# A change to a kernel

A Trainium2 kernel in Tile for eight cores. Each change is traced through the code before it is run; then its result is given, and at the end why.

## The inputs

From the reference program:

~~~python
D_MODEL = 1024
BATCH = 1
SEQ = 1024
DEPTH = 2
CHUNK = 64
Q_BLOCK = 128
EPS = 1e-6
A_HEADS = D_MODEL // 128
A_HEAD_DIM = 64
A_V_DIM = 2 * A_HEAD_DIM
B_HEAD_DIM = 64
B_Q_HEADS = D_MODEL // B_HEAD_DIM
B_KV_HEADS = 4
B_GROUP = B_Q_HEADS // B_KV_HEADS
WINDOW = 128
WINDOW_CHUNKS = WINDOW // CHUNK
D_FF = 4 * D_MODEL
N_A = (DEPTH + 1) // 2
N_B = DEPTH - N_A
kernel_name = "yoco_diffattn_swa_sink_alibi_trunk"
_drawn_inputs = setup_float32
def setup_float32(seed: int = 0) -> dict:
    key = jax.random.key(0)
    ks = jax.random.split(key, 24)
    f32 = jnp.float32
    res_scale = (2.0 * DEPTH) ** -0.5
    def nrm(k, shape, scale):
        return jax.random.normal(k, shape, f32) * scale
    def gain(k, shape):
        return 1.0 + 0.05 * jax.random.normal(k, shape, f32)
    a_qkv_out = 2 * A_HEADS * 2 * A_HEAD_DIM + A_HEADS * A_V_DIM
    return {
        "x": jax.random.normal(ks[0], (BATCH, SEQ, D_MODEL), f32),
        "attn_norm_g": gain(ks[1], (DEPTH, D_MODEL)),
        "mlp_norm_g": gain(ks[2], (DEPTH, D_MODEL)),
        "a_w_qkv": nrm(ks[3], (N_A, D_MODEL, a_qkv_out), D_MODEL ** -0.5),
        "a_q_norm_g": gain(ks[4], (N_A, A_HEAD_DIM)),
        "a_k_norm_g": gain(ks[5], (N_A, A_HEAD_DIM)),
        "a_lambda_q1": nrm(ks[6], (N_A, A_HEAD_DIM), 0.1),
        "a_lambda_k1": nrm(ks[7], (N_A, A_HEAD_DIM), 0.1),
        "a_lambda_q2": nrm(ks[8], (N_A, A_HEAD_DIM), 0.1),
        "a_lambda_k2": nrm(ks[9], (N_A, A_HEAD_DIM), 0.1),
        "a_subln_g": gain(ks[10], (N_A, A_V_DIM)),
        "a_w_o": nrm(ks[11], (N_A, A_HEADS * A_V_DIM, D_MODEL), (A_HEADS * A_V_DIM) ** -0.5 * res_scale),
        "kv_norm_g": gain(ks[12], (D_MODEL,)),
        "w_kv": nrm(ks[13], (D_MODEL, 2 * B_KV_HEADS * B_HEAD_DIM), D_MODEL ** -0.5),
        "kv_k_norm_g": gain(ks[14], (B_HEAD_DIM,)),
        "b_w_q": nrm(ks[15], (N_B, D_MODEL, B_Q_HEADS * B_HEAD_DIM), D_MODEL ** -0.5),
        "b_q_norm_g": gain(ks[16], (N_B, B_HEAD_DIM)),
        "b_sinks": nrm(ks[17], (N_B, B_Q_HEADS), 1.0),
        "b_w_o": nrm(ks[18], (N_B, B_Q_HEADS * B_HEAD_DIM, D_MODEL), (B_Q_HEADS * B_HEAD_DIM) ** -0.5 * res_scale),
        "mlp_w_up": nrm(ks[19], (DEPTH, D_MODEL, D_FF), D_MODEL ** -0.5),
        "mlp_w_down": nrm(ks[20], (DEPTH, D_FF, D_MODEL), D_FF ** -0.5 * res_scale),
    }
def setup_float32(seed=0):
    import zlib
    import numpy as np
    out = dict(_drawn_inputs(seed))
    spreads = {}
    factors = {'a_q_norm_g': 3.183,
     'a_k_norm_g': 2.784,
     'a_lambda_q1': 5.37,
     'a_lambda_k2': 8.0,
     'kv_norm_g': 7.11,
     'kv_k_norm_g': 8.0,
     'b_q_norm_g': 8.0,
     'b_sinks': 8.0}
    for name, (base, spread) in spreads.items():
        noise = np.random.default_rng([zlib.crc32(name.encode()), seed]).standard_normal(out[name].shape)
        drawn = base * np.exp(spread * noise) if base else spread * noise
        out[name] = __import__('jax').numpy.asarray(drawn.astype(out[name].dtype))
    for name, factor in factors.items():
        out[name] = (out[name] * factor).astype(out[name].dtype)
    return out
def setup_inputs():
    return {k: jnp.asarray(v).astype(jnp.bfloat16) for k, v in setup_float32(0).items()}
~~~

## The kernel

This version passes the check below.

~~~python
import contextlib
import math
import numpy as np
import concourse.bass as bass
from concourse import mybir
from concourse.kernels.custom_comms.operand import DstId, remote_transfer
from concourse.libnrt import PhysicalAddress, get_dma_mask_from_physical, logical_to_physical_core_id
BF = mybir.dt.bfloat16
FH = mybir.dt.float16
F32 = mybir.dt.float32
AF = mybir.ActivationFunctionType
ALU = mybir.AluOpType
AX = mybir.AxisListType
G8 = [list(range(8))]
EPS = 1e-6
NEG = -1e30
NB = 9
def input_shard_spec():
    return {}
def kernel(tc, ins, outs):
    nc = tc.nc
    out = outs[0]
    es = contextlib.ExitStack()
    with es:
        cst = es.enter_context(tc.sbuf_pool(name="cst", bufs=1))
        wp = es.enter_context(tc.sbuf_pool(name="wp", bufs=NB))
        ps = es.enter_context(tc.psum_pool(name="ps", bufs=4))
        pbig = es.enter_context(tc.psum_pool(name="pbig", bufs=2))
        act = es.enter_context(tc.sbuf_pool(name="act", bufs=1))
        def sm(dt=F32):
            return ps.tile([128, 512 if dt == F32 else 1024], dt, name="sm")
        def big():
            return pbig.tile([128, 1024], F32, name="big")
        pid = nc.sync.partition_id()
        x = ins["x"]
        pt_cm = tc.sbuf_pool(name="ptA", bufs=2)
        pa_cm = tc.sbuf_pool(name="pa", bufs=1)
        pa = pa_cm.__enter__()
        nc.scalar.preload_act_table_set("natural_log_exp_and_others")
        xr = pa.tile([128, 8, 1024], BF, name="xr")
        wq3 = pa.tile([128, 8, 3, 128], BF, name="wq3")
        wsrc = ins["a_w_qkv"][0].rearrange("(k p) c -> p k c", p=128)
        def ldx(t):
            nc.sync.dma_start(out=xr[:, t, :], in_=x[0, t * 128:(t + 1) * 128, :])
        ident_np = np.eye(128, dtype=np.float32)
        dA = np.abs(np.arange(1024)[None, :] - 896 - np.arange(128)[:, None]).astype(np.float16)
        rr_ = np.arange(128) % 64
        dB = np.abs(64 + rr_[:, None] - np.arange(128)[None, :]).astype(np.float32)
        blk = np.zeros((128, 130), np.float32)
        blk[:64, :64] = 1
        blk[64:, 64:128] = 1
        blk[:64, 128] = 1
        blk[64:, 129] = 1
        cf = np.concatenate([ident_np, dB, blk], axis=1).astype(np.float32)
        t_cf = nc.inline_tensor(cf, name="t_cf")
        t_da = nc.inline_tensor(dA, name="t_da")
        pc = np.zeros((8, 128, 2), np.float32)
        for c in range(8):
            pc[c, :, 0] = 2.0 ** -(c + 1)
        pc[0, :64, 1] = 1e30
        t_pc = nc.inline_tensor(pc, name="t_pc")
        cfs = cst.tile([128, 386], F32, name="cfs")
        das = pa.tile([128, 1024], FH, name="das")
        pcs = cst.tile([128, 2], F32, name="pcs")
        graw = pa.tile([48, 128], BF, name="graw")
        ldx(0)
        nc.scalar.dma_start(out=cfs[:], in_=t_cf[:, :])
        ldx(1)
        dq = nc.scalar
        dq.dma_start(out=graw[0:16, :], in_=ins["attn_norm_g"].rearrange("l (t p) -> (l t) p", p=128))
        dq.dma_start(out=graw[16:32, :], in_=ins["mlp_norm_g"].rearrange("l (t p) -> (l t) p", p=128))
        dq.dma_start(out=graw[32:40, :], in_=ins["kv_norm_g"].rearrange("(t p) -> t p", p=128))
        for r, nm in enumerate(["a_q_norm_g", "a_k_norm_g", "b_q_norm_g"]):
            src = ins[nm][0:1, :]
            dq.dma_start(out=graw[40 + r:41 + r, :].rearrange("o (h d) -> o h d", h=2), in_=src.unsqueeze(1).to_broadcast((1, 2, 64)))
        dq.dma_start(out=graw[43:44, :].rearrange("o (h d) -> o h d", h=2),
                     in_=ins["kv_k_norm_g"].rearrange("(o d) -> o d", o=1).unsqueeze(1).to_broadcast((1, 2, 64)))
        dq.dma_start(out=graw[44:45, :], in_=ins["a_subln_g"][0:1, :])
        for j in range(2):
            nc.sync.dma_start(out=wq3[:, :, j, :], in_=wsrc[:, :, bass.ds(pid * 128 + j * 1024, 128)])
        ldx(2)
        ldx(3)
        nc.sync.dma_start(out=wq3[:, :, 2, :], in_=wsrc[:, :, bass.ds(pid * 128 + 2 * 1024, 128)])
        nc.sync.dma_start(out=pcs[:], in_=t_pc[bass.ds(pid, 1), :, :].rearrange("o p c -> p (o c)"))
        dq.dma_start(out=das[:], in_=t_da[:, :])
        for t in range(4, 8):
            ldx(t)
        xo = cst.tile([128, 1024], BF, name="xo")
        nc.sync.dma_start(out=xo[:], in_=x[0, bass.ds(pid * 128, 128), :])
        dq = nc.gpsimd
        lamr = cst.tile([128, 4, 64], BF, name="lamr")
        for j, nm in enumerate(["a_lambda_q1", "a_lambda_k1", "a_lambda_q2", "a_lambda_k2"]):
            dq.dma_start(out=lamr[:, j, :], in_=ins[nm][0:1, :].to_broadcast((128, 64)))
        sinkb = cst.tile([128, 16], BF, name="sinkb")
        dq.dma_start(out=sinkb[:], in_=ins["b_sinks"][0:1, :].to_broadcast((128, 16)))
        chunks = []
        wo_a = ins["a_w_o"][0].rearrange("(h p) c -> p h c", p=128)
        wo_b = ins["b_w_o"][0].rearrange("(h p) c -> p h c", p=128)
        wkv = ins["w_kv"].rearrange("(k p) c -> p k c", p=128)
        wqb = ins["b_w_q"][0].rearrange("(k p) c -> p k c", p=128)
        ups = [ins["mlp_w_up"][l].rearrange("(k p) c -> p k c", p=128) for l in range(2)]
        dns = [ins["mlp_w_down"][l].rearrange("(k p) c -> p k c", p=128) for l in range(2)]
        idx = {}
        def add(name, src, n):
            idx[name] = len(chunks)
            chunks.append((src, n))
        half = pid % 2
        for j in range(2):
            add(("woa", j), wo_a[:, 4 * j:4 * j + 4, :], (4, 1024))
        for l in range(2):
            for j in range(4):
                add(("up", l, j), ups[l][:, :, bass.ds(half * 2048 + 512 * j, 512)], (8, 512))
            for j in range(4):
                add(("dn", l, j), dns[l][:, bass.ds(half * 16 + 4 * j, 4), :], (4, 1024))
            if l == 0:
                add(("kv", 0), wkv[:, :, :], (8, 512))
                for j in range(2):
                    add(("q", j), wqb[:, :, 512 * j:512 * j + 512], (8, 512))
                for j in range(2):
                    add(("wob", j), wo_b[:, 4 * j:4 * j + 4, :], (4, 1024))
        loaded = {}
        nxt = [0]
        def prefetch(n=1):
            for _ in range(n):
                i = nxt[0]
                if i >= len(chunks):
                    return
                src, (a, b) = chunks[i]
                t = wp.tile([128, 4096], BF, name="w")
                v = t[:].rearrange("p (a b) -> p a b", a=a)
                nc.sync.dma_start(out=v[:, :a // 2, :], in_=src[:, :a // 2, :])
                nc.sync.dma_start(out=v[:, a // 2:, :], in_=src[:, a // 2:, :])
                loaded[i] = v
                nxt[0] += 1
        def W(name):
            return loaded[idx[name]]
        prefetch(NB)
        idb = cst.tile([128, 128], BF, name="idb")
        nc.vector.tensor_copy(idb[:], cfs[:, 0:128])
        idh = cst.tile([128, 128], FH, name="idh")
        nc.vector.tensor_copy(idh[:], cfs[:, 0:128])
        idf = cfs[:, 0:128]
        blkb = cst.tile([128, 130], BF, name="blkb")
        nc.vector.tensor_copy(blkb[:], cfs[:, 256:386])
        ones = cst.tile([128, 128], BF, name="ones")
        nc.vector.memset(ones[:], 1.0)
        epsm = cst.tile([128, 128], BF, name="epsm")
        nc.vector.memset(epsm[:], 64 * EPS / 1024)
        epst = cst.tile([128, 2], F32, name="epst")
        nc.vector.memset(epst[:, 0:1], EPS)
        nc.vector.memset(epst[:, 1:2], EPS * EPS)
        ep1, ep2 = epst[:, 0:1], epst[:, 1:2]
        pt = pt_cm.__enter__()
        xT = pa.tile([128, 8, 1024], BF, name="xT")
        ssx = pa.tile([128, 8], F32, name="ssx")
        rsx = pa.tile([128, 8], F32, name="rsx")
        Gd = pa.tile([128, 8, 128], BF, name="Gd")
        qh = pa.tile([128, 1024], FH, name="qh")
        kh = pa.tile([128, 1024], FH, name="kh")
        V = pa.tile([128, 8, 128], FH, name="V")
        osend = pa.tile([128, 8, 128], FH, name="osend")
        mx = pa.tile([128, 16], F32, name="mx")
        nmx = pa.tile([128, 16], F32, name="nmx")
        sme = pa.tile([128, 16], F32, name="sme")
        rs = pa.tile([128, 16], F32, name="rs")
        def rsqrt_row(dst, src, n, scale, bias):
            t = pt.tile([128, 512], F32, name="ln")
            nc.scalar.activation(t[:, :n], src, AF.Ln, bias=bias, scale=scale)
            nc.scalar.activation(dst, t[:, :n], AF.Exp, scale=-0.5)
        oT_ps = {}
        st_e, st_w, later = {}, {}, []
        GR = [(2, 4), (4, 8), (0, 2)]
        def att_S(i):
            n = (i + 1) * 128
            e = []
            both = big() if i < 4 else None
            for c in range(2):
                S = both[:, 512 * c:512 * c + 512] if i < 4 else big()
                for kb in range(0, n, 512):
                    w = min(512, n - kb)
                    nc.tensor.matmul(S[:, kb:kb + w], lhsT=qh[64 * c:64 * c + 64, i * 128:(i + 1) * 128],
                                     rhs=kh[64 * c:64 * c + 64, kb:kb + w], start=True, stop=True)
                L = pt.tile([128, 1024], F32, name="L")
                col = 2 * i + c
                nc.vector.tensor_tensor_reduce(L[:, :n], S[:, :n], TA[:, 896 - 128 * i:1024], 1.0, 3e38,
                                               ALU.add, ALU.min, mx[:, col:col + 1])
                E = pt.tile([128, 1024], FH, name="E%d" % c)
                nc.scalar.activation(E[:, :n], L[:, :n], AF.Exp, bias=mx[:, col:col + 1], scale=-1.0,
                                     accum_out=sme[:, col:col + 1])
                e.append(E)
            st_e[i] = e
        def att_B(i):
            e = st_e.pop(i)
            dg = pt.tile([128, 2, 128], FH, name="dg")
            nc.vector.reciprocal(rs[:, 2 * i:2 * i + 2], sme[:, 2 * i:2 * i + 2])
            nc.vector.tensor_scalar(dg[:, 0, :], idh[:], rs[:, 2 * i:2 * i + 1], None, ALU.mult)
            nc.vector.tensor_scalar(dg[:, 1, :], idh[:], rs[:, 2 * i + 1:2 * i + 2], nlam[:], ALU.mult, ALU.mult)
            wT = pt.tile([128, 8, 128], FH, name="wT")
            for j0 in range(0, i + 1, 4):
                p = sm()
                m = min(4, i + 1 - j0)
                for j in range(j0, j0 + m):
                    o_ = p[:, (j - j0) * 128:(j - j0 + 1) * 128]
                    nc.tensor.matmul(o_, lhsT=e[0][:, j * 128:(j + 1) * 128], rhs=dg[:, 0, :], start=True, stop=False)
                    nc.tensor.matmul(o_, lhsT=e[1][:, j * 128:(j + 1) * 128], rhs=dg[:, 1, :], start=False, stop=True)
                dst = wT[:, j0:j0 + m, :].rearrange("p a b -> p (a b)")
                if j0 == 0:
                    nc.scalar.copy(dst, p[:, :m * 128])
                else:
                    nc.vector.tensor_copy(dst, p[:, :m * 128])
            st_w[i] = wT
        def att_C(i):
            wT = st_w.pop(i)
            for gi, (a, b) in enumerate(GR):
                if a <= i < b:
                    break
            if gi not in oT_ps:
                oT_ps[gi] = (sm(), [])
            po, done = oT_ps[gi]
            done.append(i)
            o_ = po[:, (i - a) * 128:(i - a + 1) * 128]
            for j in range(i + 1):
                nc.tensor.matmul(o_, lhsT=V[:, j, :], rhs=wT[:, j, :], start=(j == 0), stop=(j == i))
            if len(done) == b - a:
                w = (b - a) * 128
                sq = pt.tile([128, 512], BF, name="sq")
                nc.scalar.activation(sq[:, :w], po[:, :w], AF.Square)
                def fin_o():
                    p2 = sm()
                    nc.tensor.matmul(p2[:, :w], lhsT=ones[:], rhs=sq[:, :w], start=True, stop=True)
                    rr = pt.tile([128, 512], F32, name="rr")
                    rsqrt_row(rr[:, :w], p2[:, :w], w, 1.0 / 128, ep1)
                    nc.vector.scalar_tensor_tensor(osend[:, a:b, :].rearrange("p a b -> p (a b)"), po[:, :w], gk[:, 2:3], rr[:, :w], ALU.mult, ALU.mult)
                later.append(fin_o)
        def flush():
            for f in later:
                f()
            del later[:]
        def ssq(t, eng):
            if eng == 0:
                junk = pt.tile([128, 1024], BF, name="junk")
                nc.scalar.activation(junk[:], xr[:, t, :], AF.Square, accum_out=ssx[:, t:t + 1])
            else:
                junk = pt.tile([128, 1024], BF, name="junk")
                nc.vector.tensor_tensor_reduce(junk[:], xr[:, t, :], xr[:, t, :], 1.0, 0.0, ALU.mult, ALU.add, ssx[:, t:t + 1])
            nc.gpsimd.tensor_scalar(Gd[:, t, :], idf, ssx[:, t:t + 1], 1.0, ALU.mult, ALU.mult)
        def xpair(t0, engs):
            p = pbig.tile([128, 2048], BF, name="big")
            for t in (t0, t0 + 1):
                h = (t - t0) * 1024
                for k in range(8):
                    nc.tensor.transpose(p[:, h + k * 128:h + (k + 1) * 128], xr[:, t, k * 128:(k + 1) * 128], idb[:])
                nc.vector.tensor_copy(xT[:, :, t * 128:(t + 1) * 128], p[:, h:h + 1024].rearrange("p (a b) -> p a b", a=8))
                ssq(t, engs[t - t0])
        def proj_mm(hf, nm):
            sl = slice(hf * 512, hf * 512 + 512)
            p = sm()
            for k in range(8):
                nc.tensor.matmul(p[:], lhsT=wqs[:, k, nm, :], rhs=xT[:, k, sl], start=(k == 0), stop=(k == 7))
            sq = pt.tile([128, 512], BF, name="sq")
            nc.scalar.activation(sq[:], p[:], AF.Square)
            return p, sq
        def proj_norm(hf, nm, p, sq):
            sl = slice(hf * 512, hf * 512 + 512)
            p2 = sm()
            nc.tensor.matmul(p2[:], lhsT=blkb[:, 0:128], rhs=sq[:], start=True, stop=False)
            nc.tensor.matmul(p2[:], lhsT=epsm[:], rhs=Gd[:, 4 * hf:4 * hf + 4, :].rearrange("p a b -> p (a b)"), start=False, stop=True)
            rr = pt.tile([128, 512], F32, name="rr")
            rsqrt_row(rr[:], p2[:], 512, 1.0 / 64, ep2)
            if nm == 0:
                nc.vector.tensor_tensor(qh[:, sl], p[:], rr[:], ALU.mult)
            else:
                nc.vector.scalar_tensor_tensor(kh[:, sl], p[:], gk[:, 0:1], rr[:], ALU.mult, ALU.mult)
        def proj_v(hf):
            rsqrt_row(rsx[:, 4 * hf:4 * hf + 4], ssx[:, 4 * hf:4 * hf + 4], 4, 1.0 / 1024, ep1)
            p = sm()
            for t in range(4):
                for k in range(8):
                    nc.tensor.matmul(p[:, t * 128:(t + 1) * 128], lhsT=xT[:, k, hf * 512 + t * 128:hf * 512 + (t + 1) * 128],
                                     rhs=wqs[:, k, 2, :], start=(k == 0), stop=(k == 7))
            nc.vector.tensor_tensor(V[:, 4 * hf:4 * hf + 4, :], p[:].rearrange("p (a b) -> p a b", a=4),
                                    rsx[:, 4 * hf:4 * hf + 4].unsqueeze(2).to_broadcast((128, 4, 128)), ALU.mult)
        xpair(0, (0, 0))
        pg = sm(BF)
        nc.tensor.transpose(pg[:, 0:45], graw[0:45, :], idb[0:45, 0:45])
        g = cst.tile([128, 48], F32, name="g")
        nc.vector.tensor_copy(g[:, 0:45], pg[:, 0:45])
        gA0, gA1, gM = g[:, 0:8], g[:, 8:16], [g[:, 16:24], g[:, 24:32]]
        gKV = g[:, 32:40]
        gk = cst.tile([128, 4], F32, name="gk")
        nc.vector.scalar_tensor_tensor(gk[:, 0:1], g[:, 40:41], -0.125, g[:, 41:42], ALU.mult, ALU.mult)
        nc.vector.scalar_tensor_tensor(gk[:, 1:2], g[:, 42:43], 0.125, g[:, 43:44], ALU.mult, ALU.mult)
        nc.vector.tensor_scalar(gk[:, 2:3], g[:, 44:45], 0.8, None, ALU.mult)
        TA = pa.tile([128, 1024], F32, name="TA")
        nc.vector.tensor_scalar(TA[:], das[:], pcs[:, 0:1], None, ALU.mult)
        nc.vector.memset(TA[0:64, 960:1024], -NEG)
        lt = cst.tile([128, 64], F32, name="lt")
        ls = cst.tile([128, 4], F32, name="ls")
        for j in range(2):
            nc.vector.tensor_tensor_reduce(lt[:], lamr[:, 2 * j, :], lamr[:, 2 * j + 1, :], 1.0, 0.0,
                                           ALU.mult, ALU.add, ls[:, j:j + 1])
        nc.scalar.activation(ls[:, 2:4], ls[:, 0:2], AF.Exp)
        nlam = cst.tile([128, 1], F32, name="nlam")
        nc.vector.scalar_tensor_tensor(nlam[:], ls[:, 3:4], -0.2, ls[:, 2:3], ALU.add, ALU.subtract)
        sink = cst.tile([128, 16], F32, name="sink")
        nc.vector.tensor_copy(sink[:], sinkb[:])
        wqs = pa.tile([128, 8, 3, 128], FH, name="wqs")
        for k in range(8):
            nc.vector.tensor_scalar(wqs[:, k, 0:2, :], wq3[:, k, 0:2, :], gA0[:, k:k + 1], None, ALU.mult)
        xpair(2, (0, 0))
        for k in range(8):
            nc.vector.tensor_scalar(wqs[:, k, 2, :], wq3[:, k, 2, :], gA0[:, k:k + 1], None, ALU.mult)
        q0 = proj_mm(0, 0)
        k0 = proj_mm(0, 1)
        xpair(4, (0, 1))
        proj_norm(0, 0, *q0)
        proj_norm(0, 1, *k0)
        xpair(6, (0, 1))
        proj_v(0)
        order = [3, 2, 7, 6, 5, 4, 1, 0]
        att_S(3)
        q1 = proj_mm(1, 0)
        k1 = proj_mm(1, 1)
        att_S(2)
        proj_norm(1, 0, *q1)
        att_B(3)
        proj_norm(1, 1, *k1)
        proj_v(1)
        for n in range(8):
            if n:
                att_B(order[n])
            flush()
            if n + 2 < 8:
                att_S(order[n + 2])
            att_C(order[n])
        flush()
        xoT = act.tile([128, 8, 128], BF, name="xoT")
        p = sm(BF)
        for k in range(8):
            nc.tensor.transpose(p[:, k * 128:(k + 1) * 128], xo[:, k * 128:(k + 1) * 128], idb[:])
        nc.vector.tensor_copy(xoT[:].rearrange("p a b -> p (a b)"), p[:])
        oall = act.tile([128, 8, 128], FH, name="oall")
        with tc.collective(replica_groups=G8, shared_outs=[oall[:]], sems=1) as cc:
            (r,) = cc.sems
            cc.remote_dma_broadcast_einops(oall[:], osend[:], remote_sem=r, rearrange="R p S f -> S p R f")
            cc.wait_inc(r, 16, acquire=[oall[:]])
        pt_cm.__exit__(None, None, None)
        pa_cm.__exit__(None, None, None)
        pt = es.enter_context(tc.sbuf_pool(name="ptB", bufs=2))
        mid = es.enter_context(tc.sbuf_pool(name="mid", bufs=1))
        hp = [mid.tile([128, 8, 128], FH, name="hp%d" % l) for l in range(2)]
        rp = [mid.tile([128, 128], F32, name="rp%d" % l) for l in range(2)]
        pr_ = [mid.tile([128, 1024], FH, name="pr%d" % l) for l in range(2)]
        khal = mid.tile([128, 4, 64], FH, name="khal")
        vw = [mid.tile([128, 256], FH, name="vw%d" % c) for c in range(2)]
        every = [mid.tile([128, 8, 256], BF, name="every%d" % n) for n in range(4)]
        cc = es.enter_context(tc.collective(
            replica_groups=G8, sems=12,
            shared_outs=[t[:] for t in hp + rp + pr_ + every] + [khal[:], vw[0][:]]))
        sem = iter(cc.sems)
        def pair_send(dst, src):
            r = next(sem)
            for arm in tc.SwitchCoreId([mybir.EngineType.Pool], n=128):
                me = arm.pa.phys
                to = me ^ 1
                pa_ = PhysicalAddress.from_phys(to)
                cc.remote_dma_fused([remote_transfer(
                    dst_ids=[DstId(rid=pa_.rid, pnc=pa_.pnc)], dma_engine_mask=get_dma_mask_from_physical(me, to),
                    remote_sem=r.sem, src=src, dst=dst)])
            cc.wait_inc(r, 16, acquire=[dst])
        def next_send(dst, src):
            r = next(sem)
            for arm in tc.SwitchCoreId([mybir.EngineType.Pool], n=256):
                lg = arm.logical % 128
                node = arm.node_id_4 & 1
                me = arm.pa.phys
                to = logical_to_physical_core_id(lg - lg % 8 + (lg + 1) % 8, node, trn_type="TRN2")
                pa_ = PhysicalAddress.from_phys(to)
                free = get_dma_mask_from_physical(me, to)
                m = sum(1 << e for e in [e for e in range(16) if free >> e & 1][:8])
                cc.remote_dma_fused([remote_transfer(
                    dst_ids=[DstId(rid=pa_.rid, pnc=pa_.pnc)], dma_engine_mask=m,
                    remote_sem=r.sem, src=src, dst=dst)])
            cc.wait_inc(r, 8, acquire=[dst])
        def fl(t):
            return t.rearrange("p a b -> p (a b)")
        def out_proj(rhs, names, res, dst):
            for q in range(2):
                p = sm()
                for j in range(4):
                    for h in range(8):
                        w = W(names[h // 4])
                        c = (4 * q + j) * 128
                        nc.tensor.matmul(p[:, j * 128:(j + 1) * 128], lhsT=w[:, h % 4, c:c + 128], rhs=rhs[:, h, :],
                                         start=(h == 0), stop=(h == 7))
                nc.vector.tensor_tensor(fl(dst[:, 4 * q:4 * q + 4, :]), p[:], fl(res[:, 4 * q:4 * q + 4, :]), ALU.add)
        def scaled(dst, src, gcol):
            for j in range(8):
                e = nc.gpsimd if j in (2, 5, 7) else nc.vector
                e.tensor_scalar(dst[:, j, :], src[:, j, :], gcol[:, j:j + 1], 1.0, ALU.mult, ALU.mult)
        def sumsq(src):
            sq = mid.tile([128, 8, 128], BF, name="sqx")
            for q in range(2):
                nc.scalar.activation(sq[:, 4 * q:4 * q + 4, :], src[:, 4 * q:4 * q + 4, :], AF.Square)
            return sq
        def rstd_bcast(sq, name):
            p = sm()
            for j in range(8):
                nc.tensor.matmul(p[:, 0:128], lhsT=ones[:], rhs=sq[:, j, :], start=(j == 0), stop=(j == 7))
            rr = mid.tile([128, 128], F32, name=name)
            rsqrt_row(rr[:], p[:, 0:128], 128, 1.0 / 1024, ep1)
            return rr
        def mlp_up(l, xin):
            h = mid.tile([128, 8, 128], FH, name="hT")
            scaled(h, xin, gM[l])
            pair_send(hp[l][:], h[:])
            rr = rstd_bcast(sumsq(xin), "rrm")
            pair_send(rp[l][:], rr[:])
            us = [mid.tile([128, 16, 128], FH, name="u%d" % s_) for s_ in range(2)]
            for j, s_ in ((0, 0), (1, 0), (0, 1), (1, 1), (2, 0), (2, 1), (3, 0), (3, 1)):
                hh, ri = ((h, rr), (hp[l], rp[l]))[s_]
                w = W(("up", l, j))
                p = sm()
                for f in range(4):
                    for k in range(8):
                        nc.tensor.matmul(p[:, f * 128:(f + 1) * 128], lhsT=w[:, k, f * 128:(f + 1) * 128], rhs=hh[:, k, :],
                                         start=(k == 0), stop=(k == 7))
                if s_:
                    prefetch()
                rl = pt.tile([128, 4, 128], FH, name="rl")
                nc.vector.scalar_tensor_tensor(rl[:], p[:].rearrange("p (a b) -> p a b", a=4), 0.0,
                                               ri[:].unsqueeze(1).to_broadcast((128, 4, 128)), ALU.max, ALU.mult)
                nc.scalar.activation(us[s_][:, 4 * j:4 * j + 4, :], rl[:], AF.Square)
            return us
        x1 = mid.tile([128, 8, 128], F32, name="x1")
        out_proj(oall, [("woa", 0), ("woa", 1)], xoT, x1)
        us = mlp_up(0, x1)
        ps_ = mid.tile([128, 1024], FH, name="ps_")
        tsum = mid.tile([128, 1024], F32, name="tsum")
        def down_T(u, last):
            pd = big()
            for j in range(4):
                w = W(("dn", 0, j))
                for c, kk in ([(c, kk) for kk in range(4) for c in range(8)] if j < 3 else
                              [(c, kk) for c in range(8) for kk in range(4)]):
                    st = j == 0 and kk == 0
                    nc.tensor.matmul(pd[:, c * 128:(c + 1) * 128], lhsT=w[:, kk, c * 128:(c + 1) * 128], rhs=u[:, 4 * j + kk, :],
                                     start=st and c % 4 == 0, stop=(j == 3 and kk == 3), skip_group_check=True)
                if last:
                    prefetch()
            return pd
        pd = down_T(us[1], False)
        nc.vector.tensor_copy(ps_[:, 0:512], pd[:, 0:512])
        nc.scalar.copy(ps_[:, 512:1024], pd[:, 512:1024])
        pair_send(pr_[0][:], ps_[:])
        pd = down_T(us[0], True)
        nc.vector.tensor_tensor(tsum[:], fl(x1[:]), pr_[0][:], ALU.add)
        x2 = mid.tile([128, 8, 128], F32, name="x2")
        for q in range(2):
            nc.vector.tensor_tensor(fl(x2[:, 4 * q:4 * q + 4, :]), pd[:, 512 * q:512 * q + 512], tsum[:, 512 * q:512 * q + 512], ALU.add)
        mid_b = tc.sbuf_pool(name="midb", bufs=1)
        mb = mid_b.__enter__()
        Bt = mb.tile([128, 16, 128], F32, name="Bt")
        dBm = mb.tile([128, 128], F32, name="dBm")
        nc.vector.tensor_copy(dBm[:], cfs[:, 128:256])
        nc.vector.tensor_scalar(dBm[:, 0:64], dBm[:, 0:64], pcs[:, 1:2], None, ALU.add)
        for h in range(16):
            nc.vector.tensor_scalar(Bt[:, h, :], dBm[:], -float(2.0 ** (-0.5 * (h + 1))), None, ALU.mult)
        hkv = mb.tile([128, 8, 128], FH, name="hkv")
        scaled(hkv, x2, gKV)
        sq2 = sumsq(x2)
        hq = mb.tile([128, 8, 128], FH, name="hq")
        scaled(hq, x2, gA1)
        rr2 = rstd_bcast(sq2, "rr2")
        pc1 = sm()
        for j in range(8):
            nc.tensor.matmul(pc1[:, 0:1], lhsT=sq2[:, j, :], rhs=ones[:, 0:1], start=(j == 0), stop=(j == 7))
        rc2 = mid.tile([128, 1], F32, name="rc2")
        rsqrt_row(rc2[:], pc1[:, 0:1], 1, 1.0 / 1024, ep1)
        wk = W(("kv", 0))
        pk = sm()
        for gh in range(4):
            for k in range(8):
                for d in range(2):
                    nc.tensor.matmul(pk[64 * d:64 * d + 64, gh * 128:(gh + 1) * 128], lhsT=wk[:, k, gh * 64:gh * 64 + 64],
                                     rhs=hkv[:, k, :], start=(k == 0), stop=(k == 7), skip_group_check=True)
        kb = mb.tile([128, 512], F32, name="kb")
        bc4 = rr2[:].unsqueeze(1).to_broadcast((128, 4, 128))
        nc.vector.tensor_tensor(kb[:].rearrange("p (a b) -> p a b", a=4), pk[:].rearrange("p (a b) -> p a b", a=4), bc4, ALU.mult)
        sqk = pt.tile([128, 512], BF, name="sq")
        nc.scalar.activation(sqk[:], kb[:], AF.Square)
        p2 = sm()
        nc.tensor.matmul(p2[:], lhsT=blkb[:, 0:128], rhs=sqk[:], start=True, stop=True)
        rrk = pt.tile([128, 512], F32, name="rr")
        rsqrt_row(rrk[:], p2[:], 512, 1.0 / 64, ep1)
        kwin = mb.tile([128, 4, 128], FH, name="kwin")
        nc.vector.scalar_tensor_tensor(kwin[:], kb[:].rearrange("p (a b) -> p a b", a=4), gk[:, 1:2],
                                       rrk[:].rearrange("p (a b) -> p a b", a=4), ALU.mult, ALU.mult)
        pv = sm()
        for k in range(8):
            nc.tensor.matmul(pv[:, 0:256], lhsT=hkv[:, k, :], rhs=wk[:, k, 256:512], start=(k == 0), stop=(k == 7))
        nc.vector.tensor_scalar(vw[1][:], pv[:, 0:256], rc2[:], None, ALU.mult)
        nc.vector.tensor_copy(vw[0][64:128, :], vw[1][0:64, :])
        next_send(vw[0][0:64, :], vw[1][64:128, :])
        khs = mb.tile([128, 4, 64], FH, name="khs")
        nc.vector.tensor_copy(khs[:], kwin[:, :, 64:128])
        next_send(khal[:], khs[:])
        prefetch()
        qb = mb.tile([128, 8, 128], FH, name="qb")
        sqq = mb.tile([128, 8, 128], BF, name="sqq")
        for q in range(2):
            w = W(("q", q))
            p = sm()
            for f in range(4):
                for k in range(8):
                    nc.tensor.matmul(p[:, f * 128:(f + 1) * 128], lhsT=w[:, k, f * 128:(f + 1) * 128], rhs=hq[:, k, :],
                                     start=(k == 0), stop=(k == 7))
            nc.vector.tensor_tensor(qb[:, 4 * q:4 * q + 4, :], p[:].rearrange("p (a b) -> p a b", a=4), bc4, ALU.mult)
            nc.scalar.activation(sqq[:, 4 * q:4 * q + 4, :], qb[:, 4 * q:4 * q + 4, :], AF.Square)
        prefetch(2)
        pr = sm()
        for j in range(8):
            nc.tensor.matmul(pr[:, 2 * j:2 * j + 2], lhsT=sqq[:, j, :], rhs=blkb[:, 128:130], start=True, stop=True)
        rq = mid.tile([128, 16], F32, name="rq")
        rsqrt_row(rq[:], pr[:, 0:16], 16, 1.0 / 64, ep1)
        mB = mid.tile([128, 16], F32, name="mB")
        nmB = mid.tile([128, 16], F32, name="nmB")
        sB = mid.tile([128, 16], F32, name="sB")
        sk = mid.tile([128, 16], F32, name="sk")
        oB = mid.tile([128, 8, 128], FH, name="oB")
        Ens = {}
        def swa_S(gh):
            S = big()
            for c, lo, hi in ((1, 0, 128), (0, 64, 128), (0, 0, 64)):
                for j in range(4):
                    h = 4 * gh + j
                    par, tq = h % 2, h // 2
                    o = 512 * par + 128 * (j // 2)
                    pp_ = slice(64 * par, 64 * par + 64)
                    if c == 1:
                        rhs = kwin[pp_, gh, :]
                    else:
                        rhs = kwin[pp_, gh, 0:64] if lo else khal[pp_, gh, :]
                    nc.tensor.matmul(S[64 * c:64 * c + 64, o + lo:o + hi], lhsT=qb[pp_, tq, 64 * c:64 * c + 64],
                                     rhs=rhs, start=True, stop=True)
            L = pt.tile([128, 512], F32, name="L0")
            for j in range(4):
                h = 4 * gh + j
                o = 512 * (h % 2) + 128 * (j // 2)
                nc.vector.scalar_tensor_tensor(L[:, 128 * j:128 * j + 128], S[:, o:o + 128], rq[:, h:h + 1], Bt[:, h, :], ALU.mult, ALU.add)
            hs = slice(4 * gh, 4 * gh + 4)
            nc.vector.tensor_reduce(mB[:, hs], L[:, 0:512].rearrange("p (a b) -> p a b", a=4), AX.X, ALU.max)
            nc.vector.tensor_tensor(mB[:, hs], mB[:, hs], sink[:, hs], ALU.max)
            nc.vector.tensor_scalar(nmB[:, hs], mB[:, hs], -1.0, None, ALU.mult)
            E = pt.tile([128, 512], FH, name="En2")
            for j in range(4):
                h = 4 * gh + j
                nc.scalar.activation(E[:, 128 * j:128 * j + 128], L[:, 128 * j:128 * j + 128], AF.Exp, bias=nmB[:, h:h + 1],
                                     accum_out=sB[:, h:h + 1])
            nc.vector.tensor_tensor(sk[:, hs], sink[:, hs], mB[:, hs], ALU.subtract)
            nc.scalar.activation(sk[:, hs], sk[:, hs], AF.Exp)
            nc.vector.tensor_tensor(sB[:, hs], sB[:, hs], sk[:, hs], ALU.add)
            nc.vector.reciprocal(sB[:, hs], sB[:, hs])
            En = pt.tile([128, 512], FH, name="En")
            for j in range(4):
                h = 4 * gh + j
                nc.vector.tensor_scalar(En[:, 128 * j:128 * j + 128], E[:, 128 * j:128 * j + 128], sB[:, h:h + 1], None, ALU.mult)
            Ens[gh] = En
        def swa_PV(gh):
            En = Ens.pop(gh)
            pp = sm(FH)
            for j in range(4):
                nc.tensor.transpose(pp[:, 128 * j:128 * j + 128], En[:, 128 * j:128 * j + 128], idh[:])
            PT = pt.tile([128, 4, 128], FH, name="PT")
            nc.vector.tensor_copy(fl(PT[:]), pp[:, 0:512])
            po = sm()
            for j in range(4):
                par = j % 2
                for c in range(2):
                    nc.tensor.matmul(po[64 * par:64 * par + 64, 128 * (j // 2) + 64 * c:128 * (j // 2) + 64 * c + 64],
                                     lhsT=vw[c][:, 64 * gh:64 * gh + 64], rhs=PT[:, j, 64 * c:64 * c + 64], start=True, stop=True)
            nc.scalar.copy(fl(oB[:, 2 * gh:2 * gh + 2, :]), po[:, 0:256])
        swa_S(0)
        for gh in range(4):
            if gh < 3:
                swa_S(gh + 1)
            swa_PV(gh)
        x3 = mid.tile([128, 8, 128], F32, name="x3")
        out_proj(oB, [("wob", 0), ("wob", 1)], x2, x3)
        prefetch(2)
        us = mlp_up(1, x3)
        x3r = mid.tile([128, 1024], F32, name="x3r")
        p = big()
        for j in range(8):
            nc.tensor.transpose(p[:, j * 128:(j + 1) * 128], x3[:, j, :], idf)
        for q in range(2):
            nc.scalar.copy(x3r[:, 512 * q:512 * q + 512], p[:, 512 * q:512 * q + 512])
        def down_rows(p, u, lo, n):
            for kt in range(16):
                nc.tensor.matmul(p, lhsT=u[:, kt, :], rhs=W(("dn", 1, kt // 4))[:, kt % 4, lo:lo + n], start=(kt == 0), stop=(kt == 15))
        for n in range(2):
            p = sm()
            down_rows(p[:], us[1], 512 * n, 512)
            if n == 0:
                nc.vector.tensor_copy(ps_[:, 0:512], p[:])
            else:
                nc.scalar.copy(ps_[:, 512:1024], p[:])
        pair_send(pr_[1][:], ps_[:])
        nc.vector.tensor_tensor(x3r[:], x3r[:], pr_[1][:], ALU.add)
        fin = mid.tile([128, 4, 256], BF, name="fin")
        for n in range(4):
            p = sm()
            down_rows(p[:, 0:256], us[0], 256 * n, 256)
            nc.vector.tensor_tensor(fin[:, n, :], p[:, 0:256], x3r[:, 256 * n:256 * n + 256], ALU.add)
            r = next(sem)
            cc.remote_dma_broadcast_einops(every[n][:], fin[:, n, :], remote_sem=r, repeat="R p f -> S p R f")
            cc.wait_inc(r, 16, acquire=[every[n][:]])
            nc.scalar.dma_start(out=out[0].rearrange("(r p) d -> p r d", p=128)[:, :, 256 * n:256 * n + 256], in_=every[n][:])
        mid_b.__exit__(None, None, None)
~~~

## The check

Each version is built for the chip and then run in the instruction-level simulator with its race detector on. The run must end, and the outputs must be finite and agree with the reference within bounds. A version can fail by a data race, a semaphore race, a deadlock, NaN or inf, wrong values, a read of memory that it has not written, or a refusal by the build. The simulator fills memory that was never written with NaN and refuses most reads of bytes that still belong to an earlier tile. Tile gives a tile its slot at its first write; tiles of one tag take their slots in the order in which the code first writes them, while other ready work may be reordered; a deadlock over slots is found when the kernel is built. The race detector takes semaphore waits and drains, with what follows from them, as order. Queue order serves between TensorE's matmuls and transposes, except in the row-tile case below; on another engine it does not order a compute instruction's write after an earlier compute instruction's read, whatever the distance. It also counts as data races, when nothing orders them, two engines on one PSUM bank and 32-partition quadrant, reads included; two matmuls from different row tiles of one tiling mode into one bank and quadrant; and two Pool instructions in which different Q7 cores both read or both write the same 16 partitions, the cores being counted from each operand's start partition. A wait on an engine's compute instruction covers its earlier compute instructions. Most reads of SBUF or PSUM bytes last written under another tensor's name are refused, padding included.

## Change 1, to the kernel above

~~~diff
--- before.py
+++ after.py
@@ -289,7 +289,7 @@
         gKV = g[:, 32:40]
         gk = cst.tile([128, 4], F32, name="gk")
         nc.vector.scalar_tensor_tensor(gk[:, 0:1], g[:, 40:41], -0.125, g[:, 41:42], ALU.mult, ALU.mult)
-        nc.vector.scalar_tensor_tensor(gk[:, 1:2], g[:, 42:43], 0.125, g[:, 43:44], ALU.mult, ALU.mult)
+        nc.vector.scalar_tensor_tensor(gk[:, 1:2], g[:, 42:43], -0.125, g[:, 43:44], ALU.mult, ALU.mult)
         nc.vector.tensor_scalar(gk[:, 2:3], g[:, 44:45], 0.8, None, ALU.mult)
         TA = pa.tile([128, 1024], F32, name="TA")
         nc.vector.tensor_scalar(TA[:], das[:], pcs[:, 0:1], None, ALU.mult)
@@ -382,6 +382,20 @@
                     dst_ids=[DstId(rid=pa_.rid, pnc=pa_.pnc)], dma_engine_mask=m,
                     remote_sem=r.sem, src=src, dst=dst)])
             cc.wait_inc(r, 8, acquire=[dst])
+        def gather(dst, src):
+            r = next(sem)
+            for arm in tc.SwitchCoreId([mybir.EngineType.Pool], n=256):
+                lg = arm.logical % 128
+                me = arm.pa.phys
+                to = logical_to_physical_core_id(lg - lg % 8, arm.node_id_4 & 1, trn_type="TRN2")
+                pa_ = PhysicalAddress.from_phys(to)
+                free = get_dma_mask_from_physical(me, to)
+                m = sum(1 << e for e in [e for e in range(16) if free >> e & 1][:8])
+                cc.remote_dma_fused([remote_transfer(
+                    dst_ids=[DstId(rid=pa_.rid, pnc=pa_.pnc)], dma_engine_mask=m,
+                    remote_sem=r.sem, src=src, dst=dst[:, lg % 8, :])])
+                if lg % 8 == 0:
+                    cc.wait_inc(r, 64, acquire=[dst[:]])
         def fl(t):
             return t.rearrange("p a b -> p (a b)")
         def out_proj(rhs, names, res, dst):
@@ -391,7 +405,7 @@
                     for h in range(8):
                         w = W(names[h // 4])
                         c = (4 * q + j) * 128
-                        nc.tensor.matmul(p[:, j * 128:(j + 1) * 128], lhsT=w[:, h % 4, c:c + 128], rhs=rhs[:, h, :],
+                        nc.tensor.matmul(p[:, j * 128:(j + 1) * 128], lhsT=w[:, h % 4, c:c + 128], rhs=rhs(h),
                                          start=(h == 0), stop=(h == 7))
                 nc.vector.tensor_tensor(fl(dst[:, 4 * q:4 * q + 4, :]), p[:], fl(res[:, 4 * q:4 * q + 4, :]), ALU.add)
         def scaled(dst, src, gcol):
@@ -433,50 +447,48 @@
                 nc.scalar.activation(us[s_][:, 4 * j:4 * j + 4, :], rl[:], AF.Square)
             return us
         x1 = mid.tile([128, 8, 128], F32, name="x1")
-        out_proj(oall, [("woa", 0), ("woa", 1)], xoT, x1)
+        out_proj(lambda h: oall[:, h, :], [("woa", 0), ("woa", 1)], xoT, x1)
         us = mlp_up(0, x1)
         ps_ = mid.tile([128, 1024], FH, name="ps_")
         tsum = mid.tile([128, 1024], F32, name="tsum")
         def down_T(u, last):
-            pd = big()
+            pd = [sm(), sm()]
             for j in range(4):
                 w = W(("dn", 0, j))
                 for c, kk in ([(c, kk) for kk in range(4) for c in range(8)] if j < 3 else
                               [(c, kk) for c in range(8) for kk in range(4)]):
                     st = j == 0 and kk == 0
-                    nc.tensor.matmul(pd[:, c * 128:(c + 1) * 128], lhsT=w[:, kk, c * 128:(c + 1) * 128], rhs=u[:, 4 * j + kk, :],
+                    nc.tensor.matmul(pd[c // 4][:, c % 4 * 128:(c % 4 + 1) * 128], lhsT=w[:, kk, c * 128:(c + 1) * 128], rhs=u[:, 4 * j + kk, :],
                                      start=st and c % 4 == 0, stop=(j == 3 and kk == 3), skip_group_check=True)
                 if last:
                     prefetch()
             return pd
         pd = down_T(us[1], False)
-        nc.vector.tensor_copy(ps_[:, 0:512], pd[:, 0:512])
-        nc.scalar.copy(ps_[:, 512:1024], pd[:, 512:1024])
+        nc.vector.tensor_copy(ps_[:, 0:512], pd[0][:])
+        nc.scalar.copy(ps_[:, 512:1024], pd[1][:])
         pair_send(pr_[0][:], ps_[:])
         pd = down_T(us[0], True)
         nc.vector.tensor_tensor(tsum[:], fl(x1[:]), pr_[0][:], ALU.add)
         x2 = mid.tile([128, 8, 128], F32, name="x2")
         for q in range(2):
-            nc.vector.tensor_tensor(fl(x2[:, 4 * q:4 * q + 4, :]), pd[:, 512 * q:512 * q + 512], tsum[:, 512 * q:512 * q + 512], ALU.add)
+            nc.vector.tensor_tensor(fl(x2[:, 4 * q:4 * q + 4, :]), pd[q][:], tsum[:, 512 * q:512 * q + 512], ALU.add)
         mid_b = tc.sbuf_pool(name="midb", bufs=1)
         mb = mid_b.__enter__()
         Bt = mb.tile([128, 16, 128], F32, name="Bt")
         dBm = mb.tile([128, 128], F32, name="dBm")
         nc.vector.tensor_copy(dBm[:], cfs[:, 128:256])
-        nc.vector.tensor_scalar(dBm[:, 0:64], dBm[:, 0:64], pcs[:, 1:2], None, ALU.add)
         for h in range(16):
-            nc.vector.tensor_scalar(Bt[:, h, :], dBm[:], -float(2.0 ** (-0.5 * (h + 1))), None, ALU.mult)
+            nc.vector.tensor_scalar(Bt[:, h, :], dBm[:], float(2.0 ** (-0.5 * (h + 1))), None, ALU.mult)
+            nc.vector.tensor_scalar(Bt[0:64, h, 0:64], Bt[0:64, h, 0:64], pcs[0:64, 1:2], None, ALU.add)
+        nsink = mid.tile([128, 16], F32, name="nsink")
+        nc.vector.tensor_scalar(nsink[:], sink[:], -1.0, None, ALU.mult)
+        def v4(t):
+            return t.rearrange("p (a b) -> p a b", a=4)
         hkv = mb.tile([128, 8, 128], FH, name="hkv")
         scaled(hkv, x2, gKV)
         sq2 = sumsq(x2)
         hq = mb.tile([128, 8, 128], FH, name="hq")
         scaled(hq, x2, gA1)
-        rr2 = rstd_bcast(sq2, "rr2")
-        pc1 = sm()
-        for j in range(8):
-            nc.tensor.matmul(pc1[:, 0:1], lhsT=sq2[:, j, :], rhs=ones[:, 0:1], start=(j == 0), stop=(j == 7))
-        rc2 = mid.tile([128, 1], F32, name="rc2")
-        rsqrt_row(rc2[:], pc1[:, 0:1], 1, 1.0 / 1024, ep1)
         wk = W(("kv", 0))
         pk = sm()
         for gh in range(4):
@@ -484,50 +496,59 @@
                 for d in range(2):
                     nc.tensor.matmul(pk[64 * d:64 * d + 64, gh * 128:(gh + 1) * 128], lhsT=wk[:, k, gh * 64:gh * 64 + 64],
                                      rhs=hkv[:, k, :], start=(k == 0), stop=(k == 7), skip_group_check=True)
+        rr2 = rstd_bcast(sq2, "rr2")
+        pc1 = sm()
+        for j in range(8):
+            nc.tensor.matmul(pc1[:, 0:1], lhsT=sq2[:, j, :], rhs=ones[:, 0:1], start=(j == 0), stop=(j == 7))
+        rc2 = mid.tile([128, 1], F32, name="rc2")
+        rsqrt_row(rc2[:], pc1[:, 0:1], 1, 1.0 / 1024, ep1)
         kb = mb.tile([128, 512], F32, name="kb")
         bc4 = rr2[:].unsqueeze(1).to_broadcast((128, 4, 128))
-        nc.vector.tensor_tensor(kb[:].rearrange("p (a b) -> p a b", a=4), pk[:].rearrange("p (a b) -> p a b", a=4), bc4, ALU.mult)
+        nc.vector.tensor_tensor(v4(kb[:]), v4(pk[:]), bc4, ALU.mult)
         sqk = pt.tile([128, 512], BF, name="sq")
         nc.scalar.activation(sqk[:], kb[:], AF.Square)
-        p2 = sm()
-        nc.tensor.matmul(p2[:], lhsT=blkb[:, 0:128], rhs=sqk[:], start=True, stop=True)
-        rrk = pt.tile([128, 512], F32, name="rr")
-        rsqrt_row(rrk[:], p2[:], 512, 1.0 / 64, ep1)
-        kwin = mb.tile([128, 4, 128], FH, name="kwin")
-        nc.vector.scalar_tensor_tensor(kwin[:], kb[:].rearrange("p (a b) -> p a b", a=4), gk[:, 1:2],
-                                       rrk[:].rearrange("p (a b) -> p a b", a=4), ALU.mult, ALU.mult)
         pv = sm()
         for k in range(8):
             nc.tensor.matmul(pv[:, 0:256], lhsT=hkv[:, k, :], rhs=wk[:, k, 256:512], start=(k == 0), stop=(k == 7))
         nc.vector.tensor_scalar(vw[1][:], pv[:, 0:256], rc2[:], None, ALU.mult)
         nc.vector.tensor_copy(vw[0][64:128, :], vw[1][0:64, :])
         next_send(vw[0][0:64, :], vw[1][64:128, :])
+        qf = [mb.tile([128, 512], F32, name="qf%d" % q) for q in range(2)]
+        qb = [mb.tile([128, 4, 128], FH, name="qb%d" % q) for q in range(2)]
+        kwin = mb.tile([128, 4, 128], FH, name="kwin")
         khs = mb.tile([128, 4, 64], FH, name="khs")
-        nc.vector.tensor_copy(khs[:], kwin[:, :, 64:128])
-        next_send(khal[:], khs[:])
-        prefetch()
-        qb = mb.tile([128, 8, 128], FH, name="qb")
-        sqq = mb.tile([128, 8, 128], BF, name="sqq")
-        for q in range(2):
+        def q_mm(q):
             w = W(("q", q))
             p = sm()
             for f in range(4):
                 for k in range(8):
                     nc.tensor.matmul(p[:, f * 128:(f + 1) * 128], lhsT=w[:, k, f * 128:(f + 1) * 128], rhs=hq[:, k, :],
                                      start=(k == 0), stop=(k == 7))
-            nc.vector.tensor_tensor(qb[:, 4 * q:4 * q + 4, :], p[:].rearrange("p (a b) -> p a b", a=4), bc4, ALU.mult)
-            nc.scalar.activation(sqq[:, 4 * q:4 * q + 4, :], qb[:, 4 * q:4 * q + 4, :], AF.Square)
-        prefetch(2)
-        pr = sm()
-        for j in range(8):
-            nc.tensor.matmul(pr[:, 2 * j:2 * j + 2], lhsT=sqq[:, j, :], rhs=blkb[:, 128:130], start=True, stop=True)
-        rq = mid.tile([128, 16], F32, name="rq")
-        rsqrt_row(rq[:], pr[:, 0:16], 16, 1.0 / 64, ep1)
+            nc.vector.tensor_tensor(v4(qf[q][:]), v4(p[:]), bc4, ALU.mult)
+            sq = pt.tile([128, 512], BF, name="sq")
+            nc.scalar.activation(sq[:], qf[q][:], AF.Square)
+            return sq
+        def head_norm(dst, src, sq, gain):
+            p2 = sm()
+            nc.tensor.matmul(p2[:], lhsT=blkb[:, 0:128], rhs=sq[:], start=True, stop=True)
+            r_ = pt.tile([128, 512], F32, name="rr")
+            rsqrt_row(r_[:], p2[:], 512, 1.0 / 64, ep1)
+            if gain is None:
+                nc.vector.tensor_tensor(fl(dst), src, r_[:], ALU.mult)
+            else:
+                nc.vector.scalar_tensor_tensor(fl(dst), src, gain, r_[:], ALU.mult, ALU.mult)
+        s0 = q_mm(0)
+        head_norm(kwin[:], kb[:], sqk, gk[:, 1:2])
+        nc.vector.tensor_copy(khs[:], kwin[:, :, 64:128])
+        next_send(khal[:], khs[:])
+        s1 = q_mm(1)
+        head_norm(qb[0][:], qf[0][:], s0, None)
+        head_norm(qb[1][:], qf[1][:], s1, None)
+        prefetch(3)
         mB = mid.tile([128, 16], F32, name="mB")
-        nmB = mid.tile([128, 16], F32, name="nmB")
         sB = mid.tile([128, 16], F32, name="sB")
         sk = mid.tile([128, 16], F32, name="sk")
-        oB = mid.tile([128, 8, 128], FH, name="oB")
+        oB = [mid.tile([128, 4, 128], FH, name="oB%d" % q) for q in range(2)]
         Ens = {}
         def swa_S(gh):
             S = big()
@@ -541,30 +562,30 @@
                         rhs = kwin[pp_, gh, :]
                     else:
                         rhs = kwin[pp_, gh, 0:64] if lo else khal[pp_, gh, :]
-                    nc.tensor.matmul(S[64 * c:64 * c + 64, o + lo:o + hi], lhsT=qb[pp_, tq, 64 * c:64 * c + 64],
+                    nc.tensor.matmul(S[64 * c:64 * c + 64, o + lo:o + hi], lhsT=qb[tq // 4][pp_, tq % 4, 64 * c:64 * c + 64],
                                      rhs=rhs, start=True, stop=True)
             L = pt.tile([128, 512], F32, name="L0")
             for j in range(4):
                 h = 4 * gh + j
                 o = 512 * (h % 2) + 128 * (j // 2)
-                nc.vector.scalar_tensor_tensor(L[:, 128 * j:128 * j + 128], S[:, o:o + 128], rq[:, h:h + 1], Bt[:, h, :], ALU.mult, ALU.add)
+                nc.vector.tensor_tensor_reduce(L[:, 128 * j:128 * j + 128], S[:, o:o + 128], Bt[:, h, :], 1.0, 3e38,
+                                               ALU.add, ALU.min, mB[:, h:h + 1])
             hs = slice(4 * gh, 4 * gh + 4)
-            nc.vector.tensor_reduce(mB[:, hs], L[:, 0:512].rearrange("p (a b) -> p a b", a=4), AX.X, ALU.max)
-            nc.vector.tensor_tensor(mB[:, hs], mB[:, hs], sink[:, hs], ALU.max)
-            nc.vector.tensor_scalar(nmB[:, hs], mB[:, hs], -1.0, None, ALU.mult)
+            nc.vector.tensor_tensor(mB[:, hs], mB[:, hs], nsink[:, hs], ALU.min)
+            nc.vector.tensor_tensor(sk[:, hs], mB[:, hs], nsink[:, hs], ALU.subtract)
             E = pt.tile([128, 512], FH, name="En2")
+            nc.scalar.activation(sk[:, hs], sk[:, hs], AF.Exp)
             for j in range(4):
                 h = 4 * gh + j
-                nc.scalar.activation(E[:, 128 * j:128 * j + 128], L[:, 128 * j:128 * j + 128], AF.Exp, bias=nmB[:, h:h + 1],
-                                     accum_out=sB[:, h:h + 1])
-            nc.vector.tensor_tensor(sk[:, hs], sink[:, hs], mB[:, hs], ALU.subtract)
-            nc.scalar.activation(sk[:, hs], sk[:, hs], AF.Exp)
+                nc.scalar.activation(E[:, 128 * j:128 * j + 128], L[:, 128 * j:128 * j + 128], AF.Exp, bias=mB[:, h:h + 1],
+                                     scale=-1.0, accum_out=sB[:, h:h + 1])
             nc.vector.tensor_tensor(sB[:, hs], sB[:, hs], sk[:, hs], ALU.add)
             nc.vector.reciprocal(sB[:, hs], sB[:, hs])
             En = pt.tile([128, 512], FH, name="En")
             for j in range(4):
                 h = 4 * gh + j
-                nc.vector.tensor_scalar(En[:, 128 * j:128 * j + 128], E[:, 128 * j:128 * j + 128], sB[:, h:h + 1], None, ALU.mult)
+                e_ = nc.vector if j < 2 else nc.gpsimd
+                e_.tensor_scalar(En[:, 128 * j:128 * j + 128], E[:, 128 * j:128 * j + 128], sB[:, h:h + 1], 1.0, ALU.mult, ALU.mult)
             Ens[gh] = En
         def swa_PV(gh):
             En = Ens.pop(gh)
@@ -579,14 +600,14 @@
                 for c in range(2):
                     nc.tensor.matmul(po[64 * par:64 * par + 64, 128 * (j // 2) + 64 * c:128 * (j // 2) + 64 * c + 64],
                                      lhsT=vw[c][:, 64 * gh:64 * gh + 64], rhs=PT[:, j, 64 * c:64 * c + 64], start=True, stop=True)
-            nc.scalar.copy(fl(oB[:, 2 * gh:2 * gh + 2, :]), po[:, 0:256])
+            nc.scalar.copy(fl(oB[gh // 2][:, 2 * (gh % 2):2 * (gh % 2) + 2, :]), po[:, 0:256])
         swa_S(0)
         for gh in range(4):
             if gh < 3:
                 swa_S(gh + 1)
             swa_PV(gh)
         x3 = mid.tile([128, 8, 128], F32, name="x3")
-        out_proj(oB, [("wob", 0), ("wob", 1)], x2, x3)
+        out_proj(lambda h: oB[h // 4][:, h % 4, :], [("wob", 0), ("wob", 1)], x2, x3)
         prefetch(2)
         us = mlp_up(1, x3)
         x3r = mid.tile([128, 1024], F32, name="x3r")
@@ -612,8 +633,8 @@
             p = sm()
             down_rows(p[:, 0:256], us[0], 256 * n, 256)
             nc.vector.tensor_tensor(fin[:, n, :], p[:, 0:256], x3r[:, 256 * n:256 * n + 256], ALU.add)
-            r = next(sem)
-            cc.remote_dma_broadcast_einops(every[n][:], fin[:, n, :], remote_sem=r, repeat="R p f -> S p R f")
-            cc.wait_inc(r, 16, acquire=[every[n][:]])
-            nc.scalar.dma_start(out=out[0].rearrange("(r p) d -> p r d", p=128)[:, :, 256 * n:256 * n + 256], in_=every[n][:])
+            gather(every[n], fin[:, n, :])
+            for arm in tc.SwitchCoreId([mybir.EngineType.SP], n=256):
+                if arm.logical % 8 == 0:
+                    nc.sync.dma_start(out=out[0].rearrange("(r p) d -> p r d", p=128)[:, :, 256 * n:256 * n + 256], in_=every[n][:])
         mid_b.__exit__(None, None, None)
~~~

### Trace

1. Hunks in order.
   - `gk[:, 1:2]`: factor becomes -0.125.
   - New `gather`: one sem, Pool arms, mask of 8 engines, destination `dst[:, lg % 8, :]`, wait 64 in one arm.
   - `out_proj`: `rhs(h)` is now a callable.
   - `down_T`: two `sm()` banks replace one `big()`.
   - `Bt`: sign flipped, mask added afterwards; `nsink` and `v4` are new.
   - K matmuls (`pk`) move ahead of `rr2`.
   - `head_norm`, `q_mm`, `qf`, `qb` list: q is normalised before the logits; `rq` and `sqq` go. `prefetch(3)` replaces 1+2.
   - `swa_S`: negated logits with a fused min; half of `En` goes to Pool. `oB` becomes a list.
   - Tail: gather, then an SP DMA on one core in eight.

2. Sign chain. `kwin` is now minus the scaled key, and `khs`, and so `khal`, inherit it. S = -q·k, and `Bt` = +slope·distance, so L = -(old logit). Is any reader of `gk[:, 1:2]` left unflipped? The only reader is the `head_norm(kwin[:], ...)` call. `mB` starts at 3e38 and takes min(L), then min with `nsink` = -sink, giving minus the old maximum. `sk` = mB - nsink = sink - max. E = exp(-L + mB) = exp(logit - max). All three agree with the old formulas.

3. Mask. Old: 1e30 from `pcs` reached `dBm[:, 0:64]`, nonzero only on core 0, partitions 0 to 63. New: `Bt[0:64, h, 0:64]` gets `pcs[0:64, 1:2]`, the same square. The smallest old factor was 2^-8, this one is a full 1e30. On core 0 the halo is core 7's finite key, so L = 1e30 and E = exp(-1e30 + mB) = 0. The diagonal half keeps the minimum finite. No inf or NaN arises.

4. q normalisation. `q_mm` writes `qf[q]` = p·rr2 and the square into a `sq` tile. `head_norm` multiplies by `blkb[:, 0:128]`, so each 64-row block receives its head's sum at every token; Ln/Exp gives the rsqrt at scale 1/64. The old `rq` was the same factor per query row. Head h reads `qb[tq // 4][pp_, tq % 4, ...]`: h=0 gives list 0, slot 0; h=7 gives tq=3, list 0, slot 3; h=15 gives tq=7, list 1, slot 3. Each was written by `fl(dst)` of [128, 512].

5. Tag slots. Does `sq` with 2 slots jam? First writes run `sqk`, `s0`, `s1`. The third needs `sqk` released; its last reader is the matmul in `head_norm(kwin...)`, which stands before `q_mm(1)` and depends on `kb` and `sqk`, not on `s1`. `rr` runs kwin, q0, q1, each read at once. The slot chain has no cycle.

6. PSUM. `sm` has 4 banks. Order near K: `pk`, rstd's p, `pc1`, `pv`, then q0's p, which needs one of the four banks freed. `pk` is freed by `kb`, which needs `rr2`, which needs rstd's bank, already held. The next bank follows the `rsqrt_row` read. It closes. In `pk`, the d=0 and d=1 matmuls go to partitions 0:64 and 64:128, different quadrants; the Trainium skill's PSUM page gives zero regions per bank and quadrant.

7. `down_T`. `start=st and c % 4 == 0` fires at c=0 in `pd[0]` and c=4 in `pd[1]`, the first matmul in each bank. c=1 to 3 at j=0, kk=0 find cleared bits and overwrite, then kk=1 accumulates. That is what the PSUM page says for one `first_mm` per bank with disjoint columns. Two calls take four slots. VectorE reads `pd[0]` and ScalarE `pd[1]`, separate banks.

8. Weights. 9 chunks at first, 4 from `mlp_up(0)`, 4 from `down_T`, so 17 are asked for; `prefetch(3)` takes indices 17 to 19, in the slots of 8, 9, 10 (dn2, dn3, kv). kv's last readers, the `pk` and `pv` matmuls, precede. Then 20 and 21 take the q slots, and 22 takes wob0's after `out_proj`. The counts match the old ones.

9. `swa_S`/`swa_PV`. `tensor_tensor_reduce` reads one PSUM operand and one SBUF, legal on VectorE. Pool's `En` columns read `E` and `sB`, both SBUF, so Pool touches no PSUM; VectorE writes other columns. Could Pool be held by `next_send` waits? `swa_S` needs the halo before those ops anyway. `oB[gh // 2]` is written at gh 0 to 3 and read as `oB[h // 4][:, h % 4, :]`: h=5 is list 1, slot 1, written by gh=2. Space grows by about 2 KiB in `mb`, within the limit.

10. Semaphore supply. Uses: `mlp_up` 2, pair 1, `next_send` 2, `mlp_up` 2, pair 1, gather 4; 12 of `sems=12`.

11. Gather count. Each sender uses `[:8]` engines of its mask, and `next_send` with the same cut waits 8. Eight senders, core 0 itself included, give 64, the value waited for. An intermediate count says nothing, but 64 is the full sum: the DMA page's warning about two DMAs sharing a semaphore bites at partial thresholds, and here every sender's last increment is needed. Whether each mask to core 0, self included, holds 8 engines rests on `get_dma_mask_from_physical`, whose lines are left out.

12. Gather data. Sender r writes `every[n][:, r, :]`, [128, 256] from `fin[:, n, :]`; the eight slices are disjoint. `acquire=[dst[:]]` covers all eight before the SP switch reads `every[n]`. Does SP wait for Pool? The acquire is a write of `every[n]` traced in Pool's switch, and the DMA reads that tile, so Tile orders the two blocks. `fin` slices differ by n, so no overwrite of a source in flight. Non-root cores wait for nothing and nobody waits on them beyond their sends, so no cycle across cores.

13. Output. Only `logical % 8 == 0` writes `out`, in four column blocks of 256, all 1024 rows. The other cores leave theirs unwritten. Which core's output is compared is not printed, so no fault can be concluded from it.

14. Weighing. Arithmetic, slots, banks and counts all close. The riskiest new access is SP's read of `every[n]` on the root, closed by `cc.wait_inc(r, 64, acquire=[dst[:]])`. Remaining doubt: the self-send mask, the wait inside an arm, and the unwritten outputs of seven cores. The forecast is a pass.

Verdict before the run: it passes the check (chance of passing: 70 in 100).

### Result

The version passed the check.

## Why change 1 passed

A near version read memory that it had not written, or went out of bounds:

~~~text
concourse.bass_interp.WorkerFailure: Worker process crashed during simulation: 3 (exit code 1)
Worker 3 raised RuntimeError: Attempt to read data for sbuf tensor every0_830 (id: 139) accessed memory that's potentially conflicting with
- xT_195 (line 154, id: 30)
~~~

From that version to this one:

~~~diff
--- before.py
+++ after.py
@@ -635,4 +635,6 @@
             nc.vector.tensor_tensor(fin[:, n, :], p[:, 0:256], x3r[:, 256 * n:256 * n + 256], ALU.add)
             gather(every[n], fin[:, n, :])
-            nc.scalar.dma_start(out=out[0].rearrange("(r p) d -> p r d", p=128)[:, :, 256 * n:256 * n + 256], in_=every[n][:])
+            for arm in tc.SwitchCoreId([mybir.EngineType.SP], n=256):
+                if arm.logical % 8 == 0:
+                    nc.sync.dma_start(out=out[0].rearrange("(r p) d -> p r d", p=128)[:, :, 256 * n:256 * n + 256], in_=every[n][:])
         mid_b.__exit__(None, None, None)
~~~

The place where it could most easily have broken is the output copy from `every[n]`. Before the change a broadcast filled that buffer on each core. `gather` pushes all eight blocks to one core, the one with `lg % 8 == 0`, so on the other seven nothing ever writes `every[n]` under that name.

The near version issued `nc.scalar.dma_start(... in_=every[n][:])` on all cores. Worker 3 then read `every0_830`, whose bytes still conflicted with `xT_195`, a tile of the closed `pa` pool. Worker 3 is likely the core with `lg % 8 == 2`.

The wait could not protect it. `cc.wait_inc(r, 64, ...)` sits in the root's arm and executes nothing by itself. A dependent after the join waits for the largest count over the arms, and the join pads the other arms up to it, so a non-root core goes on with no data.

The passing version puts the DMA under `if arm.logical % 8 == 0:`, so the root is the one reader. There eight senders times 8 engines give the 64 that the acquire demands. The deciding rule, that most reads of SBUF or PSUM bytes last written under another tensor's name are refused, comes from the check; the message shows it applied.

The trace in hindsight. The forecast was right. Steps 13 and 14 decided it: they note that `logical % 8 == 0` alone writes `out` and place the read on the root. Step 12 reaches the right order, but the acquire is not a write that Pool makes and SP then waits for. It is a declaration, and the root's later read of `every[n]` itself waits for the count of 64. Yet step 14 names `cc.wait_inc(r, 64, acquire=[dst[:]])` as the closing line; that orders the root's read, while the `if` in the SP switch keeps seven cores off unwritten bytes, a danger the trace never states. The pass settles, for the simulator, step 11's open mask size (rested on left-out lines), step 13's unprinted choice of compared output, and the wait inside an arm. The chip: not run.

To carry over. When a broadcast becomes a gather to one core, check that every later read of the destination runs on that core alone: a wait announced in its arm does not give the other cores data.
